# A change to a kernel

A Trainium2 kernel in raw Bass. Each change is traced through the code before it is run; then its result is given, and at the end why.

## The inputs

From the reference program:

~~~python
D_MODEL = 1024
BATCH = 1
SEQ = 512
DEPTH = 2
DEC_BATCH = 1
DEC_SEQ = 32
PAST_LEN = 256
CHUNK = 64
N_META = 16
A_HEADS = 8
A_NOPE = 64
A_ROPE = 32
A_V = 64
A_LORA = 256
ROPE_THETA = 10000.0
B_QHEADS = 8
B_KVHEADS = 2
B_G = B_QHEADS // B_KVHEADS
B_HD = 64
B_WINDOW = 128
B_WCHUNKS = B_WINDOW // CHUNK
C_HEADS = 4
C_DK = 128
C_DV = 256
C_LOWRANK = 16
C_TAU = 16.0
C_BLOCK = 16
D_FF = 4 * D_MODEL
N_BRANCH = 3
Q_BLOCK = 128
EPS = 1e-6
NEG = -1e30
SPLITS = (A_HEADS * A_NOPE, A_HEADS * A_ROPE, A_LORA, A_ROPE,
          B_QHEADS * B_HD, B_KVHEADS * B_HD, B_KVHEADS * B_HD,
          C_HEADS * C_DK, C_HEADS * C_DK, C_HEADS * C_DV, C_LOWRANK, C_HEADS * C_DV,
          N_BRANCH * D_MODEL)
D_IN = sum(SPLITS)
kernel_name = 'hybrid_mla_swa_gla_stream_step'
_drawn_inputs = setup_inputs
def setup_inputs(seed: int = 0) -> dict:
    key = jax.random.key(seed)
    ks = iter(jax.random.split(key, 32))
    def nrm(shape, scale=1.0):
        return scale * jax.random.normal(next(ks), shape, jnp.float32)
    def gain(shape):
        return 1.0 + 0.05 * jax.random.normal(next(ks), shape, jnp.float32)
    win = min(B_WINDOW, PAST_LEN)
    return {
        'x_prompt': nrm((BATCH, SEQ, D_MODEL)),
        'x_sample': nrm((DEC_BATCH, DEC_SEQ, D_MODEL)),
        'cache_A_ckv': nrm((DEPTH, DEC_BATCH, PAST_LEN, A_LORA)),
        'cache_A_krope': nrm((DEPTH, DEC_BATCH, PAST_LEN, A_ROPE)),
        'cache_A_meta_ckv': nrm((DEPTH, DEC_BATCH, N_META, A_LORA)),
        'cache_A_meta_krope': nrm((DEPTH, DEC_BATCH, N_META, A_ROPE)),
        'cache_B_k': nrm((DEPTH, DEC_BATCH, win, B_KVHEADS, B_HD)),
        'cache_B_v': nrm((DEPTH, DEC_BATCH, win, B_KVHEADS, B_HD)),
        'cache_B_meta_k': nrm((DEPTH, DEC_BATCH, N_META, B_KVHEADS, B_HD)),
        'cache_B_meta_v': nrm((DEPTH, DEC_BATCH, N_META, B_KVHEADS, B_HD)),
        'state_C': nrm((DEPTH, DEC_BATCH, C_HEADS, C_DK, C_DV), 0.5),
        'meta_tokens': nrm((N_META, D_MODEL)),
        'g_pre_mix': gain((DEPTH, D_MODEL)),
        'w_in': nrm((DEPTH, D_MODEL, D_IN), D_MODEL ** -0.5),
        'g_kv': gain((DEPTH, A_LORA)),
        'w_uk': nrm((DEPTH, A_LORA, A_HEADS, A_NOPE), A_LORA ** -0.5),
        'w_uv': nrm((DEPTH, A_LORA, A_HEADS, A_V), A_LORA ** -0.5),
        'b_sinks': nrm((DEPTH, B_QHEADS), 0.5),
        'w_alpha': nrm((DEPTH, C_LOWRANK, C_HEADS * C_DK), C_LOWRANK ** -0.5),
        'b_alpha': nrm((DEPTH, C_HEADS * C_DK), 0.1),
        'g_gla': gain((DEPTH, C_DV)),
        'w_up_a': nrm((DEPTH, A_HEADS * A_V, D_MODEL), (A_HEADS * A_V) ** -0.5),
        'w_up_b': nrm((DEPTH, B_QHEADS * B_HD, D_MODEL), (B_QHEADS * B_HD) ** -0.5),
        'w_up_c': nrm((DEPTH, C_HEADS * C_DV, D_MODEL), (C_HEADS * C_DV) ** -0.5),
        'w_out': nrm((DEPTH, D_MODEL, D_MODEL), D_MODEL ** -0.5),
        'g_post_mix': gain((DEPTH, D_MODEL)),
        'g_pre_mlp': gain((DEPTH, D_MODEL)),
        'w_ff1': nrm((DEPTH, D_MODEL, D_FF), D_MODEL ** -0.5),
        'w_ff2': nrm((DEPTH, D_FF, D_MODEL), D_FF ** -0.5),
        'g_post_mlp': gain((DEPTH, D_MODEL)),
    }
def setup_inputs(seed=0):
    import zlib
    import numpy as np
    out = dict(_drawn_inputs(seed))
    spreads = {}
    factors = {'b_sinks': 8.0}
    for name, (base, spread) in spreads.items():
        noise = np.random.default_rng([zlib.crc32(name.encode()), seed]).standard_normal(out[name].shape)
        drawn = base * np.exp(spread * noise) if base else spread * noise
        out[name] = jnp.asarray(drawn.astype(out[name].dtype))
    for name, factor in factors.items():
        out[name] = (out[name] * factor).astype(out[name].dtype)
    return out
~~~

## The kernel

This version passes the check below. Parts that the changes do not touch are left out, as marked.

~~~python
import concourse.bass as bass
from concourse import mybir
from contextlib import ExitStack
import numpy as np
F32 = mybir.dt.float32
F32R = mybir.dt.float32r
ALU = mybir.AluOpType
ACT = mybir.ActivationFunctionType
AX = mybir.AxisListType
P = 128
D = 1024
KD = D // P
SEQ, META, DEC = 512, 16, 32
T = SEQ + META + DEC
# ... lines 15 to 29 left out
META0, SAMP0 = SEQ, SEQ + META
MIXED = META + DEC
# ... lines 32 to 82 left out
class Steps:
# ... lines 84 to 88 left out
    def done(self, engine, name=None):
        self.count[engine] += 1
        if name is not None:
            key = engine, self.layer, name
            assert key not in self.seen, key
            self.seen[key] = self.count[engine]
        return 1
    def mark(self, engine, name):
        self.seen[engine, self.layer, name] = self.count[engine]
    def at(self, engine, name, layer):
        if self.known is None:
            return 1
        return self.known[engine, layer, name]
def build(nc, io, known):
    st = Steps(known)
    ctx = ExitStack()
    with ctx:
# ... lines 106 to 109 left out
        def at(name, shape, dt, offset):
            size = 4 * int(np.prod(shape[1:]))
            assert offset + size <= 229344, (name, offset + size)
            return nc.alloc_sbuf_tensor_at(name, shape, dt, offset=offset)
# ... lines 114 to 123 left out
        r_r = region(row)
# ... lines 125 to 127 left out
        work = place["next"]
        BASE, MLP, MIX, EDGE = range(0, 3), range(3, 5), range(5, 9), range(9, 13)
        w_at = r_w + [work + 24 * row + 8192 * i for i in range(2)] + [work + 8192 * i for i in range(4)] + [r_oc + 8192 * i for i in range(4)]
        wraw = [at(f"wraw{s}", [P, 1024], F32, w_at[s]) for s in range(len(w_at))]
        wlo = [at(f"wlo{s}", [P, 1024], F32R, w_at[s]) for s in range(len(w_at))]
        whi = [at(f"whi{s}", [P, 1024], F32R, w_at[s] + 4096) for s in range(len(w_at))]
        def split_set(name, n, off):
            return (at(name + "_raw", [P, n, T], F32, off), at(name + "_lo", [P, n, T], F32R, off),
                    at(name + "_hi", [P, n, T], F32R, off + n * row))
# ... lines 137 to 139 left out
        hid1 = split_set("hid1", KD, work)
        hid = [hid0, hid1]
        mix = at("mix", [P, KD, T], F32, work + 16 * row)
        facc = at("facc", [P, KD, T], F32, work + 16 * row)
        nsum = at("nsum", [P, 4, T], F32, work + 24 * row + 2 * 8192)
        x = at("x", [P, KD, T], F32, r_x)
        y = at("y", [P, KD, T], F32, r_x)
        sig = at("sig", [P, 2, T], F32, r_sig)
        rstd = at("rstd", [P, T], F32, r_r)
        const = at("const", [P, NCONST], F32, r_const)
        par = at("par", [P, DEPTH * NPARAM], F32, r_par)
        g_pre_mix = at("g_pre_mix", [P, DEPTH * KD], F32, r_gpre)
# ... lines 152 to 158 left out
        wk = {"next": work}
        def wt(name, shape, dt=F32, off=None):
            size = 4 * int(np.prod(shape[1:]))
            if off is None:
                off = wk["next"]
                wk["next"] += (size + 31) // 32 * 32
            return at(name, shape, dt, off), off
        kra, _ = wt("kra", [P, T])
        keep = wk["next"]
        state, _ = wt("state", [P, 8, C_DV])
        amat, _ = wt("amat", [P, T])
        ktok, _ = wt("ktok", [P, 6, 128])
        ebl = [wt(f"ebl{i}", [P, T])[0] for i in range(2)]
        cproj = [wt(f"cproj{i}", [P, 6, T])[0] for i in range(2)]
        kend, _ = wt("kend", [P, T])
        bcum = [wt(f"bcum{i}", [P, T])[0] for i in range(2)]
        zlog, _ = wt("zlog", [P, T])
        ztmp, _ = wt("ztmp", [P, T])
        lsig, _ = wt("lsig", [P, T])
        level, _ = wt("level", [P, 2 * SEQ + (SEQ + DEC) + 3 * T + HALF])
# ... lines 179 to 183 left out
        gsq = at("gsq", [P, 2, T], F32, r_x)
        oh = at("oh", [P, 2, T], F32, r_x + 2 * row)
        vtok = at("vtok", [P, 6, 256], F32, r_x + 4 * row)
        qe = at("qe", [P, T], F32, r_x + 4 * row + 6144)
        gsig = sig
        cksq = at("cksq", [P, 2, T], F32, r_oc + 14 * row)
        ckv_off = 229344 - 2 * row
        assert wk["next"] <= ckv_off
        ckv = at("ckv", [P, KL, T], F32, ckv_off)
        q_cat = at("q_cat", [P, A_HEADS, T], F32, keep)
        oa_raw = at("oa_raw", [P, 4, 2, T], F32, keep)[:, :, 0, :]
        oa_lo = at("oa_lo", [P, 4, 2, T], F32R, keep)[:, :, 0, :]
        oa_hi = at("oa_hi", [P, 4, 2, T], F32R, keep)[:, :, 1, :]
        wk["next"] = keep + 8 * row
        k_cat, k_off = wt("k_cat", [P, A_HEADS, KCOLS])
        qr = at("qr", [P, 2, T], F32, k_off + 6 * 4 * KCOLS)
        qcos = at("qcos", [P, T], F32, k_off + 4 * 4 * KCOLS)
        cct = at("cct", [P, KL, CKEYS], F32, r_x + 4 * row)
        va, _ = wt("va", [P, 4, 512])
        va_48, _ = wt("va_48", [P, 512])
        va_mix, va_cm = va_48[0:MIXED, :], va_48[64:64 + META, :]
        va_c, _ = wt("va_c", [P, 2, 512])
        p_off = wk["next"]
        prob = [wt(f"prob{i}", [P, 1056])[0] for i in range(2)]
        wuk = at("wuk", [P, KL, 512], F32, p_off)
# ... lines 209 to 215 stand in the diff
        assert a_end <= ckv_off and p_off + 8192 + row + 4 * KCOLS <= ckv_off, a_end
        wk["next"] = keep + 8 * row
        ob_raw, ob_lo, ob_hi = split_set("ob", 4, wk["next"])
        wk["next"] += 8 * row
        qb = at("qb", [P, 4, T], F32, wk["next"])
        wk["next"] += 4 * row
        kb = at("kb", [P, T], F32, ckv_off)
        vb = at("vb", [P, T], F32, ckv_off + row)
        v_own, _ = wt("v_own", [P, 4, 128])
        v_prev, _ = wt("v_prev", [80, 3, 128])
        v_mix, _ = wt("v_mix", [MIXED, 128])
        kb_c, _ = wt("kb_c", [P, WIN + META])
        vb_c, _ = wt("vb_c", [P, 128])
        vb_cm, _ = wt("vb_cm", [META, 128])
        ptf_b = [ptf, wt("ptf_second", [P, 2, 512])[0]]
        ptm_b, _ = wt("ptm_pair", [META, 2, 192])
        vb_keys, _ = wt("vb_keys", [P, 3, META + CHUNK])
        assert wk["next"] <= p_off, (wk["next"], p_off)
        dps = [ctx.enter_context(nc.psum_tensor(f"dense{i}", [P, 512], F32)) for i in range(2)]
        ps = ctx.enter_context(nc.psum_tensor("att", [P, 6, 512], F32))
        S0, S1, M_, T0, T1, O_ = range(6)
        PAIRS = [slice(0, 2), slice(3, 5)]
        pe_done, act_done, dve_done, pool_done = (sem(n) for n in ("pe_done", "act_done", "dve_done", "pool_done"))
# ... lines 239 to 250 left out
        rtmp = at("rtmp", [P, T], F32, p_off + 8192)
        DENSE_BANKS = [dps[0][:, 0:HALF], dps[1][:, 0:HALF]] + [ps[:, b, 0:HALF] for b in (T0, T1, M_, O_)]
        TWO, THREE, SIX = range(2), (0, 1, 4), range(6)
        FOUR = (0, 1, 4, 5)
        OWN, PREV = (S0, T0), (S1, T1)
# ... lines 256 to 259 left out
        VTOK_BANKS = [M_, O_, T1]
        VA_TILES = [
            [(ckv, 0, 128, va[:, 0, :]), (ckv, 128, 128, va[:, 1, :])],
            [(ckv, 256, 128, va[:, 2, :]), (ckv, 384, 128, va[:, 3, :])],
            [(cct, 0, 128, va_c[:, 0, :]), (cct, 128, 128, va_c[:, 1, :])],
            [(cct, PAST, META, va_cm[:, :]), (ckv, META0, MIXED, va_mix[:, :])],
# ... lines 266 to 269 left out
        PAIR_BANK = (S0, S1, T0)
# ... lines 271 to 286 left out
        for i, m in enumerate((1, 2, 4, 8, 16)):
            a = 2 * 128 + i * (META + DEC) // 2
            TAIL[m] = [(META0, META, a), (SAMP0, DEC, a + META // 2)] if m < 16 else [(SAMP0, DEC, a)]
# ... lines 290 to 297 left out
        def program(block):
            H = (slice(0, HALF), slice(HALF, T))
            def A(e, n, layer=None):
                return st.at(e, n, st.layer if layer is None else layer)
# ... lines 302 to 335 left out
            JOBS = {"a": [("a", t, i) for t in range(4) for i in range(4)]}
# ... lines 337 to 519 left out
            for l_ in range(DEPTH):
                for u in range(NU):
                    n_ = sum(slot_of[k] == slot_of[l_, u] for k in loads)
# ... lines 523 to 607 left out
            def tiles_of(br, i):
                return (0, 4) if br == "a" and i == 0 else (i,)
# ... lines 610 to 670 left out
            def _(pe):
# ... lines 672 to 681 left out
                def dense_unit(u, hfs):
                    kind, n = UNITS[u]
                    nout, kt = outs_of(kind)
# ... lines 685 to 768 left out
                def gla(h, s):
# ... lines 770 to 781 left out
                    if s == "p lev 0":
# ... lines 783 to 787 left out
                        for i, pair in enumerate(PAIR):
                            pe.wait_ge(dve_done, A("dve", f"gla lev {h} {i}"))
                            for n_, m in ((1, pair[1]), (0, pair[0])):
                                e = level_of(m)
                                rows = 64 if m == 64 else P
                                for sb in range(4):
                                    c0 = 256 * n_ + 64 * sb
                                    late = halves_of(m, e[:, 128 * sb:128 * sb + 128])[1]
                                    mm = pe.matmul(ps[0:rows, PAIR_BANK[i], c0:c0 + 64].rearrange("p (g t) -> p g t", t=m),
                                                   e[:, 128 * sb:128 * sb + rows], late, start=(n_ == 1 and sb == 0), stop=True,
                                                   skip_group_check=True)
                            mm.then_inc(pe_done, st.done("pe", f"gla lev {h} {i}"))
                    if s == "p lev 1":
# ... lines 801 to 819 left out
                        for a, n in ((META0, META), (SAMP0, DEC)):
                            c0 = TAIL_SELF + a - META0
                            mm = pe.matmul(ps[0:n, O_, c0:c0 + n], kk[:, a:a + n], q[:, a:a + n], start=False, stop=True,
                                           skip_group_check=True)
                        mm.then_inc(pe_done, st.done("pe", f"gla lev {h} 4"))
                    if s == "p ktok":
                        pe.wait_ge(dve_done, A("dve", f"gla kend {h}"))
                        pe.wait_ge(dve_done, A("dve", f"gla amat {h} 2"))
                        for i in range(4):
                            c = slice(128 * i, 128 * i + 128)
                            mm = pe.transpose(ps[:, T1, c], kend[:, c], c_("ident"))
                        mm.then_inc(pe_done, st.done("pe", f"gla ktok {h} 0"))
                        for i, (a, n) in enumerate(((META0, META), (SAMP0, DEC))):
                            mm = pe.transpose(ps[0:n, T0, 128 * i:128 * i + 128], kend[:, a:a + n], c_("ident"))
                        mm.then_inc(pe_done, st.done("pe", f"gla ktok {h} 1"))
                    if s == "p vtok":
# ... lines 836 to 838 left out
                        for g, pair in enumerate(VTOK_PAIRS):
                            for c, sb in enumerate(pair):
# ... lines 841 to 845 left out
                    if s == "p kv":
# ... lines 847 to 850 left out
                        for sb in range(6):
                            a, n = SUPER[sb]
                            bank = (S0, S1, T0)[sb // 2]
                            mm = pe.matmul(ps[:, bank, 256 * (sb % 2):256 * (sb % 2) + 256], ktok[0:n, sb, :],
                                           vtok[0:n, sb, :], start=(sb % 2 == 0), stop=True, skip_group_check=True)
                        mm.then_inc(pe_done, st.done("pe", f"gla kv {h}"))
                    if s == "p o":
                        pe.wait_ge(dve_done, A("dve", f"gla state {h}"))
                        for vt in range(2):
                            for sb in range(6):
                                a, n = SUPER[sb]
                                if n == 128:
                                    dst = ps[:, (M_, O_)[vt], a:a + n]
                                else:
                                    dst = ps[:, T1, 48 * vt + a - SEQ:48 * vt + a - SEQ + n]
                                first = (sb == 1) or (vt == 0 and sb == 0)
                                pe.matmul(dst, vtok[0:n, sb, 128 * vt:128 * vt + 128], amat[0:n, a:a + n],
                                          start=first, stop=(sb == 0), skip_group_check=True)
                                if sb == 0:
                                    continue
                                mm = pe.matmul(dst, state[:, STATE_IN[sb], 128 * vt:128 * vt + 128],
                                               qe[:, a:a + n], start=False, stop=True, skip_group_check=True)
                        mm.then_inc(pe_done, st.done("pe", f"gla o {h}"))
                    if s == "p ms":
                        pe.wait_ge(dve_done, A("dve", f"gla sum {h}"))
                        for hf in range(2):
                            mm = pe.matmul(ps[:, (M_, O_)[hf], 0:HALF], c_("ones_v"), gsq[:, 0, H[hf]], start=True, stop=True)
                        mm.then_inc(pe_done, st.done("pe", f"gla ms {h}"))
                def prep_a(s):
                    if s in ("square", "load", "load cache"):
                        return
                    if s == 0:
                        pe.wait_ge(act_done, A("act", "ckv sq"))
                        for k in range(KL):
                            for hf in range(2):
                                mm = pe.matmul(ps[:, (M_, O_)[hf], 0:HALF], c_("ones_v"), cksq[:, k, H[hf]],
# ... lines 887 to 908 left out
                    elif s in (4, 5, 6, 7):
# ... lines 910 to 912 left out
                        for hf, (c0, n) in enumerate(((0, 256), (256, T - 256))):
# ... lines 914 to 923 left out
                    else:
                        pe.wait_ge(a_loaded["w_uv"], 16 * (l + 1))
                        for i, (src, a, n, _) in enumerate(VA_TILES[s - 10]):
# ... lines 927 to 930 left out
                def scores(br, j):
                    _, t, i = JOBS[br][j]
                    if br == "a":
# ... lines 934 to 938 left out
                                _, pu, po, ph = lent[l, b]
                                e = evac_engine(UNITS[pu][0])
                                pe.wait_ge(by_name[e], A(e, f"evac {pu} {po} {ph}"))
                            for e, name in PREP_A_OVER:
                                pe.wait_ge({"act": act_done, "dve": dve_done, "pool": pool_done}[e], A(e, name))
                        for a in range(2):
                            h = 2 * t + a
                            if i < 3:
# ... lines 947 to 954 stand in the diff
                            if i == 0:
                                mm = pe.matmul(ps[0:MIXED, S0 + a, 144:144 + K_META], q_cat[:, h, META0:T], k_cat[:, h, 0:K_META],
                                               start=False, stop=True, skip_group_check=True)
                    mm.then_inc(pe_done, st.done("pe", f"{br} scores {j}"))
                def turn(br, j):
                    _, t, i = JOBS[br][j]
# ... lines 961 to 967 stand in the diff
                        for a in range(2):
                            for kt in range(i + 1):
                                pe.transpose(ps[:, T0 + a, 128 * kt:128 * kt + 128], pb[:, a, META + 128 * kt:META + 128 * kt + 128],
                                             c_("ident"))
                            mm = pe.transpose(ps[0:META, O_, 256 + 128 * a:384 + 128 * a],
                                              pb[:, a, 0:META], c_("ident"))
                            if i == 0:
                                pm = prob_view(j, 4)
                                idn = const[0:MIXED, 0:MIXED]
# ... lines 977 to 1003 stand in the diff
                        pe.wait_ge(dve_done, A("dve", f"a o {len(jobs) - 1}"))
                        for i in range(4):
                            pe.transpose(ps[:, T0, 128 * i:128 * i + 128], vb[:, 128 * i:128 * i + 128], c_("ident"))
                        pe.wait_ge(act_done, A("act", "b keys"))
                        for i in range(3):
                            pe.transpose(ps[0:META + CHUNK, T1, 128 * i:128 * i + 128], vb_keys[:, i, :], c_("ident"))
                        mm = pe.transpose(ps[0:MIXED, T1, 384:512], vb[:, META0:T], c_("ident"))
                        mm.then_inc(pe_done, st.done("pe", "b vtok"))
                def b_scores(i):
                    if i > 0:
                        pe.wait_ge(dve_done, A("dve", f"b turned {i - 1} 1"))
# ... lines 1015 to 1019 left out
                    for g in range(B_G):
                        qc = slice(128 * i, 128 * i + 128) if i < 4 else slice(META0, T)
                        rows = P if i < 4 else MIXED
                        for n_ in range(2):
                            for t in range(2):
                                r64 = slice(64 * t, 64 * t + 64)
                                if i < 4:
                                    first = max(128 * i - CHUNK, 0)
                                    o, key = ((0, kb[r64, META0:SAMP0]), (META, kb[r64, first:128 * i + 128]))[n_]
                                    c0 = 208 * (g % 2) + o
                                else:
                                    o, key = ((0, kb_c[r64, :]), (WIN + META, kb[r64, META0:T]))[n_]
                                    c0 = 192 * (g % 2) + o
                                mm = pe.matmul(ps[0:rows, OWN[t] + g // 2, c0:c0 + key.shape[1]], qb[r64, g, qc], key,
                                               start=(g % 2 == 0 and n_ == 0), stop=True, skip_group_check=True)
                    mm.then_inc(pe_done, st.done("pe", f"b scores {i}"))
                def b_turn(i, t):
                    pe.wait_ge(pool_done, A("pool", f"b prob {i} {t}"))
                    pb = prob_b(i, t)
                    for g in range(B_G):
                        if i < 4:
                            c = slice(128 * g, 128 * g + 128)
# ... lines 1042 to 1044 left out
                        else:
                            idn = const[0:MIXED, 0:MIXED]
                            c = 48 * g
                            pe.transpose(ps[:, OWN[t], c:c + 48], pb[:, g, 0:WIN], idn)
                            pe.transpose(ps[0:MIXED, PREV[t], c:c + 48], pb[:, g, 144:192], idn)
                            mm = pe.transpose(ps[0:META, PREV[t], 192 + c:240 + c], pb[:, g, 128:144], idn)
                    mm.then_inc(pe_done, st.done("pe", f"b turn {i} {t}"))
                def b_values(i):
                    pe.wait_ge(dve_done, A("dve", f"b turned {i} 1"))
                    _, pu, po, ph = lent[l, "values", i]
                    pe.wait_ge(dve_done, A("dve", f"evac {pu} {po} {ph}"))
                    if i < 4:
                        r = slice(0, key_count("b", i) - 128)
                        parts = [(v_own[:, i, :], lambda t: ptf_b[t][:, 0, :]),
                                 (v_prev[r, max(i - 1, 0), :], lambda t: ptf_b[t][r, 1, :])]
                    else:
                        parts = [(vb_c[:, :], lambda t: ptf_b[t][:, 0, 0:192]), (v_mix[:, :], lambda t: ptf_b[t][0:MIXED, 1, 0:192]),
                                 (vb_cm[:, :], lambda t: ptm_b[:, t, :])]
                    for n_, (v, pt) in enumerate(parts):
                        for t in range(2):
                            h64 = slice(64 * t, 64 * t + 64)
                            mm = pe.matmul(ps[h64, O_, 0:512 if i < 4 else 192], v[:, h64], pt(t),
                                           start=(n_ == 0), stop=(n_ == len(parts) - 1), skip_group_check=True)
                    mm.then_inc(pe_done, st.done("pe", f"b values {i}"))
                for l, step in order:
# ... lines 1070 to 1084 left out
                    elif step[0] == "b":
                        if step[2] == "scores":
                            b_scores(step[1])
                        elif step[2] == "values":
                            b_values(step[1])
                        elif step[2].startswith("turn"):
                            b_turn(step[1], int(step[2][-1]))
                    elif step[0] == "att":
                        br, j = step[1], step[2]
                        n = len(JOBS[br])
                        if j < n:
# ... lines 1096 to 1103 stand in the diff
                def store(dst, src, e, name):
                    act.wait_ge({"act": act_done, "dve": dve_done}[e], A(e, name))
                    act.dma_start(dst, src).then_inc(stored, 16)
                    count["stored"] += 16
                count = {"stored": 0}
                def w_hi(u):
                    slot = slot_of[l, u]
                    act.wait_ge(w_loaded[slot], loads[l, u])
                    act.activation(whi[slot][:, :], wraw[slot][:, :], ACT.Copy).then_inc(act_done, st.done("act", f"w hi {u}"))
                def round_tile(dst, src, wait, name):
                    act.wait_ge(*wait)
                    act.activation(dst, src, ACT.Copy).then_inc(act_done, st.done("act", name))
# ... lines 1116 to 1167 left out
                def after_evac(u, hfs):
                    kind, n = UNITS[u]
                    if kind == "ff1":
                        g = n // 8
                        c = H[hfs[0]] if len(hfs) == 1 else slice(0, T)
# ... lines 1173 to 1178 left out
                def square(u, hf, src):
# ... lines 1180 to 1183 left out
                    dst = nsum[:, 0, H[hf]] if n == 0 else nsum[:, 2, H[i % 2]]
                    act.activation(dst, src, ACT.Square).then_inc(act_done, st.done("act", f"sq {which} {n} {hf}"))
# ... lines 1186 to 1193 left out
                def square_x(which, j, hf):
# ... lines 1195 to 1198 left out
                    dst = nsum[:, 1 if j == 0 else 3, :].rearrange("p (a n) -> p a n", a=2)
                    act.activation(dst, x[:, 2 * j:2 * j + 2, H[hf]], ACT.Square).then_inc(act_done, st.done("act", f"sq {which} {j} {hf}"))
# ... lines 1201 to 1216 left out
                def gla(h, s):
# ... lines 1218 to 1279 left out
                    if s == "v o":
# ... lines 1281 to 1289 left out
                        act.activation(oh[:, :, 0:SEQ], ps[:, M_::3, :], ACT.Copy).then_inc(act_done, st.done("act"))
# ... lines 1291 to 1305 left out
                def prep_a(s):
# ... lines 1307 to 1343 left out
                    if s not in ("square", "load", "load cache", 0) and prep_evac(s) == "act":
# ... lines 1345 to 1362 left out
                        else:
                            for i, (_, _, n, dst) in enumerate(VA_TILES[s - 10]):
                                act.activation(dst, ps[0:n, pair.start + i, :], ACT.Copy).then_inc(
# ... lines 1366 to 1397 left out
                for l, step in order:
# ... lines 1399 to 1421 left out
                    elif step[0] == "prep_b":
                        if step[1] == 0:
                            act.wait_ge(pe_done, A("pe", f"a values {len(jobs) - 1}"))
# ... lines 1425 to 1429 left out
                            for dst, name in ((kb_c, "b_k"), (vb_c, "b_v"), (vb_cm, "b_vm")):
                                act.dma_start(dst[:, :], io[name][bass.ds(l, 1)].rearrange("a p n -> (a p) n")).then_inc(b_loaded, 16)
# ... lines 1432 to 1439 left out
                        if step[1] == 1:
                            act.wait_ge(pe_done, A("pe", "b vtok"))
                            act.activation(v_own[:, :, :].rearrange("p a n -> p (a n)"), ps[:, T0, :], ACT.Copy).then_inc(act_done, st.done("act", "b vtok"))
# ... lines 1443 to 1458 left out
            def _(dve):
# ... lines 1460 to 1482 left out
                def add_later(u, hf):
                    add_waiting()
                    waiting.append((u, hf))
                def evac(u, outs, hfs):
# ... lines 1487 to 1492 left out
                    for o in (range(outs_of(kind)[0]) if outs is None else outs):
                        for hf in hfs:
# ... lines 1495 to 1527 left out
                            elif kind == "qb":
                                if n == 0 and hf == 0:
                                    dve.wait_ge(pe_done, A("pe", f"a values {len(jobs) - 1}"))
# ... lines 1531 to 1737 left out
                def prep_a(s):
# ... lines 1739 to 1745 left out
                    if s == 1:
                        dve.wait_ge(pe_done, A("pe", "prep a 1"))
                        rotate(kra[64:96, :], kra[64:96, :], prep_pair(1), slice(64, 96), "prep a 1")
# ... lines 1749 to 1752 left out
                        for c0 in (CKEYS, K_META):
                            dve.tensor_copy(k_rope[96:128, c0:c0 + META], kra[64:96, META0:SAMP0]
                                            ).then_inc(dve_done, st.done("dve", "rope k" if c0 == K_META else None))
                    if s in (2, 3):
                        rotate(qcos[:, :], qr[:, s - 2, :], prep_pair(s), slice(0, P), f"prep a {s}")
                        dve.wait_ge(stored, STORES * l + 32 * C_HEADS)
                        for j in range(4):
                            r = slice(32 * j, 32 * j + 32)
# ... lines 1761 to 1763 left out
                    if s >= 4 and prep_evac(s) == "dve":
                        pair = prep_pair(s)
                        dve.wait_ge(pe_done, A("pe", f"prep a {s}"))
                        if s < 8:
                            if s == 7:
                                dve.wait_ge(act_done, A("act", "qraw 1"))
                            for a, r in ((0, slice(0, 64)), (1, slice(64, 128))):
# ... lines 1771 to 1773 left out
                                dve.tensor_copy(k_cat[0:64, h, CKEYS:K_META], ps[r, pair.start + 1, 256:256 + MIXED]).then_inc(dve_done, st.done("dve"))
                                dve.tensor_copy(k_cat[0:64, h, K_META:K_FRAME], ps[r, pair.start + 1, 256:256 + META]
                                                ).then_inc(dve_done, st.done("dve", f"prep a {s}" if a == 1 else None))
                        elif s < 10:
                            for a, r in ((0, slice(0, 64)), (1, slice(64, 128))):
# ... lines 1779 to 1781 left out
                        else:
                            for i, (_, _, n, dst) in enumerate(VA_TILES[s - 10]):
                                dve.tensor_copy(dst, ps[0:n, pair.start + i, :]).then_inc(dve_done, st.done("dve", f"prep a {s}" if i == len(VA_TILES[s - 10]) - 1 else None))
                def att(br, j, up):
                    n = len(JOBS[br])
                    if j < n:
                        _, t, i = JOBS[br][j]
                        pb = prob_view(j, i)
                        nk = key_count(br, i)
                        rows = P if i < 4 else MIXED
# ... lines 1792 to 1796 left out
                        if br == "a" and i < 4:
                            nf = 128 * (i + 1)
                            c0 = nf if i == 3 else META + nf
# ... lines 1800 to 1807 left out
                        elif br == "a" and i == 3:
                            nf = nk - META
                            mt = ps[0:rows, M_, 0:32].rearrange("p (a n) -> p a n", a=2)
                            dve.tensor_reduce(sm[:, 0:2], ps[:, S0:S1 + 1, 0:nf], AX.X, ALU.max).then_inc(dve_done, st.done("dve"))
# ... lines 1812 to 1814 left out
                            dve.tensor_tensor(pb[:, :, META:nk], ps[:, S0:S1 + 1, 0:nf], mx.to_broadcast([P, 2, nf]), ALU.subtract).then_inc(dve_done, st.done("dve"))
# ... lines 1816 to 1818 left out
                        if br == "a" and i == 0:
                            pb = prob_view(j, 4)
                            rows = MIXED
                            sm = stat[0:rows, j % 2, :]
                            ms = c_("mask_s", MIXED).rearrange("p (a n) -> p a n", a=1).to_broadcast([MIXED, 2, 320])
                            link(dve.tensor_tensor(pb[0:rows, :, :], ps[0:rows, S0:S1 + 1, 144:464], ms, ALU.add), f"a shift {j}")
                            link(dve.tensor_reduce(sm[:, 6:8], pb[0:rows, :, :], AX.X, ALU.max))
                            mx = sm[:, 6:8].rearrange("p (a n) -> p a n", n=1)
                            dve.tensor_tensor(pb[0:rows, :, :], pb[0:rows, :, :], mx.to_broadcast([rows, 2, 320]), ALU.subtract
                                              ).then_inc(dve_done, st.done("dve", f"a shift {j} 4"))
                    if up is not None:
                        evac(up, [0], (0, 1))
# ... lines 1831 to 1856 stand in the diff
                        for tile in tiles_of(br, i):
                            s0 = 2 if br == "a" and tile == 4 else 0
                            sm = stat[0:P if tile < 4 else MIXED, j % 2, :]
                            dve.wait_ge(act_done, A("act", f"{br} exp {j} {tile}"))
                            dve.reciprocal(sm[:, 12 + s0:12 + s0 + k], sm[:, 8 + s0:8 + s0 + k]
                                           ).then_inc(dve_done, st.done("dve", f"{br} rsum {j} {tile}"))
                def b(i, what, up):
                    rows = P if i < 4 else MIXED
# ... lines 1865 to 1890 left out
                    if what.startswith("turn"):
                        t = int(what[-1])
                        dve.wait_ge(pe_done, A("pe", f"b turn {i} {t}"))
                        pt = ptf_b[t]
                        if i < 4:
                            r = slice(0, key_count("b", i) - 128)
                            dve.tensor_copy(pt[:, 0, :], ps[:, OWN[t], :]).then_inc(dve_done, st.done("dve"))
                            dve.tensor_copy(pt[r, 1, :], ps[r, PREV[t], :]).then_inc(dve_done, st.done("dve", f"b turned {i} {t}"))
                        else:
                            dve.tensor_copy(pt[:, 0, 0:192], ps[:, OWN[t], 0:192]).then_inc(dve_done, st.done("dve"))
                            dve.tensor_copy(pt[0:MIXED, 1, 0:192], ps[0:MIXED, PREV[t], 0:192]).then_inc(dve_done, st.done("dve"))
                            dve.tensor_copy(ptm_b[:, t, :], ps[0:META, PREV[t], 192:384]).then_inc(dve_done, st.done("dve", f"b turned {i} {t}"))
                    if what == "values":
                        dve.wait_ge(pe_done, A("pe", f"b values {i}"))
                        w = 128 if i < 4 else MIXED
                        dve.tensor_copy(ob_raw[:, :, BLOCKS[i]], ps[:, O_, 0:4 * w].rearrange("p (g n) -> p g n", g=4)
# ... lines 1907 to 1909 left out
                for at_step, (l, step) in enumerate(order):
# ... lines 1911 to 1935 left out
                    elif step[0] == "prep_b":
                        if step[1] == 1:
                            dve.wait_ge(pe_done, A("pe", "b vtok"))
                            dve.tensor_copy(v_prev[:, :, :].rearrange("p a n -> p (a n)"), ps[0:80, T1, 0:384]).then_inc(dve_done, st.done("dve"))
                            dve.tensor_copy(v_mix[:, :], ps[0:MIXED, T1, 384:512]).then_inc(dve_done, st.done("dve", "b vtok"))
# ... lines 1941 to 1953 left out
            def _(pool):
# ... lines 1955 to 1965 left out
                def evac(u, hfs):
                    kind, n = UNITS[u]
                    if kind == "ff1":
                        s = hid[n // 8 % 2]
                        c = H[hfs[0]] if len(hfs) == 1 else slice(0, T)
# ... lines 1971 to 2015 left out
                def att(br, j):
                    n = len(JOBS[br])
                    if j < n:
                        _, t, i = JOBS[br][j]
                        k = 2
                        for tile in tiles_of(br, i):
# ... lines 2022 to 2027 left out
                            pool.tensor_tensor(pb[0:rows, :, :], pb[0:rows, :, :], rs, ALU.mult
                                               ).then_inc(pool_done, st.done("pool", f"{br} prob {j}" if tile == tiles_of(br, i)[-1] else None))
# ... lines 2030 to 2190 left out
    _, known = program(None)
    nc, _ = program(known)
# ... lines 2193 to 2203 left out
~~~

## The check

Each version is built for the chip and then run in the instruction-level simulator with its race detector on. The run must end, and the outputs must be finite and agree with the reference within bounds. A version can fail by a data race, a semaphore race, a deadlock, NaN or inf, wrong values, a read of memory that it has not written, or a refusal by the build. The simulator fills memory that was never written with NaN and refuses most reads of bytes that still belong to an earlier tile.

## Change 1, to the kernel above

~~~diff
--- before.py
+++ after.py
@@ -209,7 +209,9 @@
         wuv = at("wuv", [P, KL, 512], F32, p_off + 4096)
         ptf_off = wk["next"]
         ptf, _ = wt("ptf", [P, 2, 512])
-        ptm, _ = wt("ptm", [META, 256])
+        pt_last, _ = wt("pt_last", [P, 2, 128])
+        pt_third = at("pt_third", [P, 2, 256], F32, r_r)
+        ptm = at("ptm", [META, 2, 256], F32, work)
         stat, _ = wt("stat", [P, 2, 24])
         k_rope = at("k_rope", [P, KCOLS], F32, p_off + 8192 + row)
         a_end = wk["next"]
@@ -947,8 +949,7 @@
                                 mm = pe.matmul(ps[:, S0 + a, 0:META + 128 * (i + 1)], q_cat[:, h, 128 * i:128 * i + 128],
                                                k_cat[:, h, K_META:K_FRAME + 128 * (i + 1)], start=True, stop=True, skip_group_check=True)
                             else:
-                                if j >= 3:
-                                    pe.wait_ge(dve_done, A("dve", f"a o {j - 3}"))
+                                pe.wait_ge(dve_done, A("dve", f"a mixed {j - 3}"))
                                 pe.matmul(ps[:, S0 + a, 0:SEQ], q_cat[:, h, 384:SEQ], k_cat[:, h, K_FRAME:KCOLS], start=True, stop=True)
                                 mm = pe.matmul(ps[:, M_, META * a:META * a + META], q_cat[:, h, 384:SEQ], k_cat[:, h, K_META:K_FRAME],
                                                start=(a == 0), stop=True, skip_group_check=True)
@@ -961,7 +962,7 @@
                     pe.wait_ge(pool_done, A("pool", f"{br} prob {j}"))
                     if j >= 1:
                         pe.wait_ge(dve_done, A("dve", f"{br} turned {j - 1}"))
-                    if j >= 2:
+                    if j >= 2 and j % 2:
                         pe.wait_ge(dve_done, A("dve", f"{br} o {j - 2}"))
                     pb = prob_view(j, i)
                     if br == "a":
@@ -977,27 +978,33 @@
                                 for n_, (c0, w) in enumerate(((0, 128), (128, 128), (CKEYS, MIXED), (PAST, META))):
                                     mm = pe.transpose(ps[0:w, T0 + a, 128 + 48 * n_:176 + 48 * n_], pm[0:MIXED, a, c0:c0 + w], idn)
                     mm.then_inc(pe_done, st.done("pe", f"{br} turn {j}"))
-                def values(br, j):
-                    _, t, i = JOBS[br][j]
-                    pe.wait_ge(dve_done, A("dve", f"{br} turned {j}"))
-                    if j >= 1:
-                        pe.wait_ge(dve_done, A("dve", f"{br} o {j - 1}"))
-                    if br == "a":
-                        for tile in tiles_of(br, i):
-                            dst = ps[:, O_, 0:128] if tile < 4 else ps[:, M_, 0:MIXED]
-                            if tile < 4:
-                                parts = [(va[:, kt, :], lambda a, kt=kt: ptf[:, a, 128 * kt:128 * kt + 128]) for kt in range(i + 1)]
-                                parts.append((va_mix[0:META, :], lambda a: ptm[:, 128 * a:128 * a + 128]))
-                            else:
-                                parts = [(va_c[:, 0, :], lambda a: ptf[:, a, 128:176]), (va_c[:, 1, :], lambda a: ptf[:, a, 176:224]),
-                                         (va_mix[:, :], lambda a: ptf[0:MIXED, a, 224:272]),
-                                         (va_cm[:, :], lambda a: ptf[64:64 + META, a, 272:320])]
-                            for n_, (v, pt) in enumerate(parts):
-                                for a in range(2):
-                                    hc = slice(64 * (2 * t + a), 64 * (2 * t + a) + 64)
-                                    mm = pe.matmul(dst[64 * a:64 * a + 64, :], v[:, hc], pt(a),
-                                                   start=(n_ == 0), stop=(n_ == len(parts) - 1), skip_group_check=True)
-                    mm.then_inc(pe_done, st.done("pe", f"{br} values {j}"))
+                def values(j):
+                    _, t, i = JOBS["a"][j]
+                    pe.wait_ge(dve_done, A("dve", f"a turned {j}"))
+                    if j >= 2 and i % 2:
+                        pe.wait_ge(dve_done, A("dve", f"a o {j - 2}"))
+                    both = slice(0, 256)
+                    second = slice(128, 256)
+                    tiles = [(va[:, 0, :], lambda a: ptf[:, a, 0:256], both)]
+                    if i == 1:
+                        tiles += [(va[:, 1, :], lambda a: ptf[:, a, 384:512], second)]
+                    else:
+                        tiles += [(va[:, 1, :], lambda a: ptf[:, a, 256:512], both),
+                                  (va[:, 2, :], lambda a: pt_third[:, a, :], both),
+                                  (va[:, 3, :], lambda a: pt_last[:, a, :], second)]
+                    tiles += [(va_mix[0:META, :], lambda a: ptm[:, a, :], both)]
+                    dst = ps[:, O_, 0:256]
+                    if i == 0:
+                        dst, mixed = ps[:, M_, 0:MIXED], slice(0, MIXED)
+                        tiles = [(va_c[:, 0, :], lambda a: pt_third[:, a, 0:48], mixed), (va_c[:, 1, :], lambda a: pt_third[:, a, 48:96], mixed),
+                                 (va_mix[:, :], lambda a: pt_third[0:MIXED, a, 96:144], mixed),
+                                 (va_cm[:, :], lambda a: pt_third[64:64 + META, a, 144:192], mixed)]
+                    for n_, (v, pt, cols) in enumerate(tiles):
+                        for a in range(2):
+                            hc = slice(64 * (2 * t + a), 64 * (2 * t + a) + 64)
+                            mm = pe.matmul(dst[64 * a:64 * a + 64, cols], v[:, hc], pt(a),
+                                           start=(n_ == 0), stop=(n_ == len(tiles) - 1), skip_group_check=True)
+                    mm.then_inc(pe_done, st.done("pe", f"a values {j}"))
                 def prep_b(s):
                     if s == 0:
                         pe.wait_ge(act_done, A("act", f"evac {UIDX['vb', 0]} 0 1"))
@@ -1096,8 +1103,8 @@
                             scores(br, j)
                         if 1 <= j <= n:
                             turn(br, j - 1)
-                        if j >= 2:
-                            values(br, j - 2)
+                        if j >= 2 and JOBS[br][j - 2][2] != 2:
+                            values(j - 2)
             @block.scalar
             def _(act):
                 act.preload_act_table_set("natural_log_exp_and_others")
@@ -1831,26 +1838,38 @@
                     if 1 <= j <= n:
                         jj = j - 1
                         _, t, i = JOBS[br][jj]
-                        if jj >= 1:
+                        if jj >= 1 and jj % 2 == 0:
                             dve.wait_ge(pe_done, A("pe", f"{br} values {jj - 1}"))
                         dve.wait_ge(pe_done, A("pe", f"{br} turn {jj}"))
                         if br == "a":
-                            nf = 224 if i == 0 else 128 * (i + 1)
-                            dve.tensor_copy(ptf[:, :, 0:nf], ps[:, T0:T1 + 1, 0:nf]).then_inc(dve_done, st.done("dve"))
+                            turned = ps[:, T0:T1 + 1, :]
+                            col = 128 * (i % 2)
+                            for_two = ptf.rearrange("p a (k n) -> p a k n", k=2)[:, :, :, col:col + 128]
                             if i == 0:
-                                dve.tensor_copy(ptf[0:MIXED, :, 224:272], ps[0:MIXED, T0:T1 + 1, 224:272]).then_inc(dve_done, st.done("dve"))
-                                dve.tensor_copy(ptf[64:64 + META, :, 272:320], ps[0:META, T0:T1 + 1, 272:320]).then_inc(dve_done, st.done("dve"))
-                            dve.tensor_copy(ptm[:, 0:256], ps[0:META, O_, 256:512]).then_inc(dve_done, st.done("dve", f"a turned {jj}"))
-                    if j >= 2:
+                                dve.tensor_copy(ptf[:, :, 0:128], turned[:, :, 0:128]).then_inc(dve_done, st.done("dve"))
+                                dve.tensor_copy(pt_third[:, :, 0:96], turned[:, :, 128:224]).then_inc(dve_done, st.done("dve"))
+                                dve.tensor_copy(pt_third[0:MIXED, :, 96:144], turned[0:MIXED, :, 224:272]).then_inc(dve_done, st.done("dve"))
+                                dve.tensor_copy(pt_third[64:64 + META, :, 144:192], turned[0:META, :, 272:320]).then_inc(dve_done, st.done("dve"))
+                            else:
+                                dve.tensor_copy(for_two, turned[:, :, 0:256].rearrange("p a (k n) -> p a k n", k=2)
+                                                ).then_inc(dve_done, st.done("dve"))
+                            if i >= 2:
+                                dve.tensor_copy(pt_third[:, :, col:col + 128], turned[:, :, 256:384]).then_inc(dve_done, st.done("dve"))
+                            if i == 3:
+                                dve.tensor_copy(pt_last[:, :, :], turned[:, :, 384:512]).then_inc(dve_done, st.done("dve"))
+                            dve.tensor_copy(ptm[:, :, col:col + 128], ps[0:META, O_, 256:512].rearrange("p (a n) -> p a n", a=2)
+                                            ).then_inc(dve_done, st.done("dve", f"a turned {jj}"))
+                    if j >= 2 and JOBS[br][j - 2][2] == 0:
+                        jj = j - 2
+                        dve.wait_ge(pe_done, A("pe", f"{br} values {jj}"))
+                        dve.tensor_copy(oa_raw[:, JOBS[br][jj][1], META0:T], ps[:, M_, 0:MIXED]
+                                        ).then_inc(dve_done, st.done("dve", f"a mixed {jj}"))
+                    if j >= 2 and j % 2:
                         jj = j - 2
                         _, t, i = JOBS[br][jj]
                         dve.wait_ge(pe_done, A("pe", f"{br} values {jj}"))
-                        qc = slice(128 * i, 128 * i + 128) if i < 4 else slice(META0, T)
-                        w = 128 if i < 4 else MIXED
-                        if br == "a":
-                            if i == 0:
-                                dve.tensor_copy(oa_raw[:, t, META0:T], ps[:, M_, 0:MIXED]).then_inc(dve_done, st.done("dve"))
-                            dve.tensor_copy(oa_raw[:, t, qc], ps[:, O_, 0:w]).then_inc(dve_done, st.done("dve", f"a o {jj}"))
+                        dve.tensor_copy(oa_raw[:, t, 128 * i - 128:128 * i + 128], ps[:, O_, 0:256]
+                                        ).then_inc(dve_done, st.done("dve", f"a o {jj}"))
                     if j < n:
                         k = 2
                         i = JOBS[br][j][2]
~~~

### Trace

1. Hunks in order.
 - Hunk 1: `ptm` moves from a [16,256] slot to [16,2,256] at `work`. `pt_last` [128,2,128] takes a slot, and `pt_third` [128,2,256] is placed at `r_r`.
 - Hunk 2: the `i == 3` score wait becomes "a mixed {j-3}" (bank M_).
 - Hunk 3: `turn` waits for "a o {j-2}" only for odd j (bank O_).
 - Hunk 4: `values` covers two query blocks in O_ 0:256, or the mixed tile in M_.
 - Hunk 5: `values` is skipped for i = 2.
 - Hunk 6: DVE copies turned probabilities into paired layouts, waits for values only at even jj, and evacuates M_ under "a mixed" and O_ in pairs under "a o".

2. Space. Old `ptm` took 256*4 = 1024 bytes and `pt_last` takes 2*128*4 = 1024, so `stat`, `a_end` and later offsets stay put. `pt_third` is 2048 bytes inside the `rstd` row of T*4 = 560*4 = 2240. New `ptm` is 2048 bytes inside `kra`, also 2240, and ends before `keep`. No space fault.

3. Does `ptm` destroy live `kra` data? The printed uses of `kra` are rows 64:96, while `ptm` covers rows 0:16. If `kra` holds something in rows 0:16, its writer and reader are in left-out lines. GLA's buffers start at `keep`, under `q_cat`, so GLA's use of them must be over before `q_cat` is filled. The printed lines show no live reader of rows 0:16 at "a turned 0". `hid1` and the MIX weight slot 0 also cover `work`, but both cover `oa` too, so their writers must come after the consumption of `oa`, which follows values 15.

4. Is `rstd` live during attention? Tokens lie on the free dimension of `rstd`. The `vb` unit is evacuated by ACT ("act", "evac ... 0 1"), whose scale is an immediate or a [128,1] operand (the Trainium skill, ScalarE: Activation LUTs). One such activation cannot apply a per-token factor, which suggests that the dense input is already normalised. Normalisation of `ckv` feeds `k_cat`, then scores 0, turn 0 and turned 0, so such a read precedes the first `pt_third` write. The exact `rstd` lines are left out; nothing printed shows a use inside the attention.

5. `pt_last` lies at p_off+8448+4096 = p_off+12544, where `ptm` was, but on all partitions. `k_rope` starts at p_off+8192+2240 = p_off+10432 and may reach it. `ptf` overlaps `k_rope` already and is first written at turned 0, before `pt_last` at turned 3. Scores 0 needs the finished `k_cat`, so the rope data is consumed earlier.

6. Layout of the first pair.
 - jj = 0 writes `ptf[:, :, 0:128]`, key tile 0 of block 0.
 - jj = 1 has col = 128, so `for_two` writes 128:256 and 384:512. Values 1 reads 0:256, then 384:512 into columns 128:256, then `ptm[:, a, 0:256]`, whose halves came from turned 0 and turned 1. Every byte is written, and columns 256:384, meant for tile 1 of block 0, are not read.
 - Second pair: jj = 2 writes 0:128 and 256:384 of `ptf`, and `pt_third` 0:128. jj = 3 writes the other halves, plus `pt_last`. Values 3 reads exactly these.
 - `for_two` has three free dimensions, and its first two merge (512 = 2*256). The operand is legal. `rearrange` is applied to the tensor itself, a documented form.

7. Mixed tile. Turn 0 places four parts at T columns 128, 176, 224 and 272. `turned[:, :, 128:224]` goes to `pt_third` 0:96, 224:272 goes to 96:144 on rows 0:48, and 272:320 goes to rows 64:80 at 144:192. Values 0 reads those columns, with `va_cm` at partition 64 matching rows 64:80.

8. Can a copy overwrite a buffer under a PE read?
 - jj = 1 has no values wait, but values 0 reads only `pt_third` and jj = 1 writes only `ptf` and `ptm`.
 - jj = 2 writes `pt_third` and waits for values 1. PE matmuls complete in program order (the Trainium skill, TensorE: Matmul & The Clock Gate), so values 0 is finished too.
 - jj = 3 follows that wait, with no values 2 in between.
 - jj = 4 waits for values 3. jj = 14 waits for values 13. Closed on all buffers.

9. Bank O_: can PE write while DVE reads, even in other columns? The Trainium skill, PSUM, makes the unit bank × quadrant.
 - PE step 3 issues turn 2, then values 1. DVE's turned 2 reads O_ 256:512, but jj = 2 is even and waits for values 1.
 - PE step 2 issues turn 1 and values 0. Values 0 writes M_, so turned 1 reading O_ meets no PE write. Turn 2 waits for turned 1.
 - DVE "a o 1" runs in step 3. The next O_ writer is turn 3, odd, which waits for "a o 1". Values 3 waits for it as well.
 - Turn 4 precedes values 3 and waits for turned 3, so nothing is reading O_. Turn 5 waits for "a o 3". At the end, values 15 waits for "a o 13", and "b vtok" waits for "a o 15".

10. Bank M_. Values 0 writes 0:48 and DVE step 2 evacuates it as "a mixed 0". Scores 3 waits for it, and scores 7 waits for "a mixed 4". Do the step 3 reads of M_ (`mt`) still precede values 4? Values 4 waits for "a turned 4", a DVE count beyond the incremented job 3 shift operations. "a o 3" is no longer needed there.

11. Accumulation in O_. The first matmul in each half has start over columns 0:256, and later ones use `both` or `second`. The halves a = 0 and a = 1 occupy partitions 0:64 and 64:128, different quadrants, so one start does not clear the other's bits. A transpose into O_ may clear bits between groups, but no group is open then: values 1 and values 3 run without a turn inside them.

12. Names and loop ends. `values` runs for i = 0, 1 and 3. DVE waits name values 0, 4, 8, 12 under "mixed" and odd numbers elsewhere. "a o" exists for odd jj to 15, with the loop reaching j = 17. "a values 15" and "a o 15", used by the b phase, exist. Left-out users of "a o" or "a values" cannot be checked.

13. Does `oa_raw` overwrite queries still needed? It shares bytes with `q_cat` head 2t. "a mixed 4t" writes META0:T after values 4t, and scores 4t has used those queries. "a o 4t+1" writes columns 0:256 and "a o 4t+3" writes 256:512, each after the scores of those blocks. Moving the first block later is harmless.

14. Deadlock. PE step 3 needs "a mixed 0" from DVE step 2, which needs values 0 from PE step 2, which needs turned 0 from DVE step 1. PE turn 3 in step 4 needs "a o 1" from DVE step 3, which needs values 1 from PE step 3. Each link goes to an earlier position; no cycle.

15. Weighing. The riskiest new access is the DVE read of O_ 256:512 beside a values write. It is closed by `if jj >= 1 and jj % 2 == 0` waiting for values, since even values use M_ or do not exist. The remaining doubt is the placement over `rstd` and `kra`, whose full use is partly left out. The forecast is that the version passes.

Verdict before the run: it passes the check (chance of passing: 82 in 100).

### Result

The version passed the check. It also gave the right result on a Trainium2 chip.

## Why change 1 passed

A near version failed with a data race:

~~~text
PsumBankConflict: PSUM bank conflict (core 0): DVE READ(att) and the earlier PE WRITE(att) both use PSUM bank 4, partitions 0-31, and nothing orders them: the earlier instruction is PE instruction #2293 and engine DVE is only synchronized with PE instructions through #2278.
Prior Instruction I-3456 :  PE Matmult out=[dt.float32@att_set+1088:[[3072, 64], [1, 48]]] in=[dt.float32@pt_third_148_set:[[512, 128], [1, 48]], dt.float32@va_c_141_set:[[1024, 128], [1, 64]]] start_tensor_calc=True stop_tensor_calc=False tile_size=(128, 64) tile_position=(0, 0) 
[cut]
~~~

From that version to this one (the hunks that bear on the fault; 2 others are left out):

~~~diff
--- before.py
+++ after.py
@@ -950,4 +950,5 @@
                                                k_cat[:, h, K_META:K_FRAME + 128 * (i + 1)], start=True, stop=True, skip_group_check=True)
                             else:
+                                pe.wait_ge(dve_done, A("dve", f"a mixed {j - 3}"))
                                 pe.matmul(ps[:, S0 + a, 0:SEQ], q_cat[:, h, 384:SEQ], k_cat[:, h, K_FRAME:KCOLS], start=True, stop=True)
                                 mm = pe.matmul(ps[:, M_, META * a:META * a + META], q_cat[:, h, 384:SEQ], k_cat[:, h, K_META:K_FRAME],
@@ -991,17 +994,15 @@
                                   (va[:, 3, :], lambda a: pt_last[:, a, :], second)]
                     tiles += [(va_mix[0:META, :], lambda a: ptm[:, a, :], both)]
-                    groups = [(ps[:, O_, 0:256], tiles)]
-                    if i == 1:
-                        mixed = slice(0, MIXED)
-                        groups.append((ps[:, M_, 64:64 + MIXED], [
-                            (va_c[:, 0, :], lambda a: pt_third[:, a, 0:48], mixed), (va_c[:, 1, :], lambda a: pt_third[:, a, 48:96], mixed),
-                            (va_mix[:, :], lambda a: pt_third[0:MIXED, a, 96:144], mixed),
-                            (va_cm[:, :], lambda a: pt_third[64:64 + META, a, 144:192], mixed)]))
-                    for dst, parts in groups:
-                        for n_, (v, pt, cols) in enumerate(parts):
-                            for a in range(2):
-                                hc = slice(64 * (2 * t + a), 64 * (2 * t + a) + 64)
-                                mm = pe.matmul(dst[64 * a:64 * a + 64, cols], v[:, hc], pt(a),
-                                               start=(n_ == 0), stop=(n_ == len(parts) - 1), skip_group_check=True)
+                    dst = ps[:, O_, 0:256]
+                    if i == 0:
+                        dst, mixed = ps[:, M_, 0:MIXED], slice(0, MIXED)
+                        tiles = [(va_c[:, 0, :], lambda a: pt_third[:, a, 0:48], mixed), (va_c[:, 1, :], lambda a: pt_third[:, a, 48:96], mixed),
+                                 (va_mix[:, :], lambda a: pt_third[0:MIXED, a, 96:144], mixed),
+                                 (va_cm[:, :], lambda a: pt_third[64:64 + META, a, 144:192], mixed)]
+                    for n_, (v, pt, cols) in enumerate(tiles):
+                        for a in range(2):
+                            hc = slice(64 * (2 * t + a), 64 * (2 * t + a) + 64)
+                            mm = pe.matmul(dst[64 * a:64 * a + 64, cols], v[:, hc], pt(a),
+                                           start=(n_ == 0), stop=(n_ == len(tiles) - 1), skip_group_check=True)
                     mm.then_inc(pe_done, st.done("pe", f"a values {j}"))
                 def prep_b(s):
@@ -1103,5 +1104,5 @@
                         if 1 <= j <= n:
                             turn(br, j - 1)
-                        if j >= 2 and j % 2:
+                        if j >= 2 and JOBS[br][j - 2][2] != 2:
                             values(j - 2)
             @block.scalar
@@ -1859,10 +1860,13 @@
                             dve.tensor_copy(ptm[:, :, col:col + 128], ps[0:META, O_, 256:512].rearrange("p (a n) -> p a n", a=2)
                                             ).then_inc(dve_done, st.done("dve", f"a turned {jj}"))
+                    if j >= 2 and JOBS[br][j - 2][2] == 0:
+                        jj = j - 2
+                        dve.wait_ge(pe_done, A("pe", f"{br} values {jj}"))
+                        dve.tensor_copy(oa_raw[:, JOBS[br][jj][1], META0:T], ps[:, M_, 0:MIXED]
+                                        ).then_inc(dve_done, st.done("dve", f"a mixed {jj}"))
                     if j >= 2 and j % 2:
                         jj = j - 2
                         _, t, i = JOBS[br][jj]
                         dve.wait_ge(pe_done, A("pe", f"{br} values {jj}"))
-                        if i == 1:
-                            dve.tensor_copy(oa_raw[:, t, META0:T], ps[:, M_, 64:64 + MIXED]).then_inc(dve_done, st.done("dve"))
                         dve.tensor_copy(oa_raw[:, t, 128 * i - 128:128 * i + 128], ps[:, O_, 0:256]
                                         ).then_inc(dve_done, st.done("dve", f"a o {jj}"))
~~~

The tightest place is bank M_, which carries both job 3's meta scores and the mixed tile. In the near version `values(1)` also wrote the mixed tile to `ps[:, M_, 64:64 + MIXED]`. The message's PE write `att_set+1088` is 2*512 + 64, that group's `va_c[:, 0, :]` matmul. It came after `scores` 3 in the same step, while DVE still had to read `ps[0:rows, M_, 0:32]` for job 3. That read is likely the one named; the message is cut before it. DVE had waited only for an earlier PE instruction (through #2278; the write is #2293). Different columns do not help, by the message and by the PSUM page's bank × quadrant rule.

This version issues the mixed tile at `values(0)`, one step before `scores` 3. DVE reads it as "a mixed 0", and `pe.wait_ge(dve_done, A("dve", f"a mixed {j - 3}"))` holds the M_ matmuls of `scores` 3 until that read is done. DVE's job 3 read then follows `scores` 3. The next mixed write, `values(4)`, waits for "a turned 4", which follows the job 3 reads on DVE. `scores` 7 waits for "a mixed 4" in the same way. The chip result was also right.

The trace in hindsight. Step 10 decided it. It traces M_ from values 0 through "a mixed 0" to scores 3, and orders values 4 behind job 3's `mt` reads by "a turned 4". The near run failed in that bank. Step 15 names O_ as the riskiest access; its closing argument in step 9 holds, but M_ is where the near version broke. Steps 3 and 4 rested on inference about left-out uses of `kra` and `rstd`. The passing run settles for the check that `ptm` and `pt_third` destroy nothing still needed there.

To carry over. When a value group moves to another pipeline step and shares a PSUM bank with scores, list every read and write of that bank per step, whatever the columns, and find the wait between each PE write and the DVE reads on either side.
